# A change to a kernel

A Trainium2 kernel in raw Bass. Each change is traced through the code before it is run; then its result is given, and at the end why.

## The inputs

From the reference program:

~~~python
D_MODEL = 1024
BATCH = 1
SEQ = 256
DEPTH = 4
N_MIXERS = 3
PLE_DIM = 256
D_FF = 2816
EPS = 1e-6
HG_HEADS = 8
HG_DK = D_MODEL // HG_HEADS
HG_DV = D_MODEL // HG_HEADS
HG_CHUNK = 64
ML_HEADS = 4
ML_DQK = D_MODEL // 2 // ML_HEADS
ML_DV = D_MODEL // ML_HEADS
ML_CHUNK = 64
ML_GATE_CAP = 15.0
SW_HEADS = 16
SW_KV_HEADS = 4
SW_GROUP = SW_HEADS // SW_KV_HEADS
SW_HD = 64
WINDOW = 128
SW_BLOCK = 128
N_A = (DEPTH + 2) // 3
N_B = (DEPTH + 1) // 3
N_C = DEPTH // 3
DEPTH_2 = 1
HEAD_DIM = 64
BRANCH_WIDTH = D_MODEL // 2
A_GROUPS = ((128, 1), (512, 4), (2048, 16))
A_HEADS = BRANCH_WIDTH // HEAD_DIM
B_HEADS = BRANCH_WIDTH // HEAD_DIM
B_KV_HEADS = B_HEADS // 4
M_HEADS = 4
M_HEAD_DIM = BRANCH_WIDTH // M_HEADS
N_MEM = 256
GRID_W = 64
ROPE_THETA = 10000.0
Q_BLOCK = 128
NORM_EPS = 1e-6
NEG_INF = -1e30
N_BRANCHES = 3
A_QKV = 3 * len(A_GROUPS) * A_HEADS * HEAD_DIM
B_Q = B_HEADS * HEAD_DIM
B_KV = B_KV_HEADS * HEAD_DIM
M_Q = M_HEADS * M_HEAD_DIM
def setup_inputs(seed=0):
    out = dict(first_inputs(seed))
    for name, value in second_inputs(seed + 1).items():
        if name != "x":
            out[name + "_2"] = value
    return out
def setup_inputs(seed=0):
    import zlib
    import numpy as np
    out = dict(_drawn_inputs(seed))
    spreads = {}
    factors = {'hg_g_norm': 3.362,
     'ml_norm': 6.156,
     'sw_q_norm': 8.0,
     'sw_k_norm': 8.0,
     'sw_sinks': 117.573,
     'b_merge_2': 3.172,
     'q_norm_2': 3.883,
     'k_norm_2': 14.668,
     'g_mem_2': 9.524,
     'w_br_a_2': 3.67,
     'g_post_2': 5.481}
    for name, (base, spread) in spreads.items():
        noise = np.random.default_rng([zlib.crc32(name.encode()), seed]).standard_normal(out[name].shape)
        drawn = base * np.exp(spread * noise) if base else spread * noise
        out[name] = __import__('jax').numpy.asarray(drawn.astype(out[name].dtype))
    for name, factor in factors.items():
        out[name] = (out[name] * factor).astype(out[name].dtype)
    return out
~~~

## The kernel

This version passes the check below. Parts that the changes do not touch are left out, as marked.

~~~python
from contextlib import ExitStack
import numpy as np
import concourse.bass as bass
from concourse import mybir
F32 = mybir.dt.float32
F32R = mybir.dt.float32r
U8 = mybir.dt.uint8
ALU = mybir.AluOpType
ACT = mybir.ActivationFunctionType
AX_X = mybir.AxisListType.X
P = 128
T = 256
TB = T // P
D_MODEL = 1024
KC = D_MODEL // P
# ... lines 16 to 29 left out
HD = 64
# ... lines 31 to 35 left out
BRANCHES = (1, 2, 0)
UNIT = 2048
RAW = 4
SPLIT = 3
BANKS = 4
MO_HIDDEN = 6
HIDDEN_AT = 4352
LATE = (2, 3, 0, 1)
IDLE_STEPS = 12
KINDS = {
    "ffn": dict(units=HCH + STEPS, banks=HCH, norms=1, resid=KC, hidden=HCH, acc=1),
    "ple": dict(units=5, banks=4, norms=1, resid=KC, ple=1),
# ... lines 48 to 54 stand in the diff
def starts(phases):
    done, out = {}, []
    for kind, _ in phases:
        out.append(dict(done))
        for what, n in KINDS[kind].items():
# ... lines 60 to 62 left out
def columns_unit(w, cols):
    return w[:, cols].reshape(KC, P, 256).transpose(1, 0, 2).reshape(P, UNIT)
# ... lines 65 to 70 left out
def wide_units(w, cols):
    for r0 in (0, 512):
        yield w[r0:r0 + 512, cols].reshape(4, P, 512).transpose(1, 0, 2).reshape(P, UNIT)
def span(a, n=256):
    return np.arange(a, a + n)
# ... lines 76 to 128 left out
def second_units(a):
# ... lines 130 to 137 left out
    mg = ga + 3 * 512
# ... lines 139 to 147 left out
    for half in range(2):
        for part in range(2):
            for g in range(A_GROUPS):
                yield columns_unit(w, span(part * gh + g * 512 + 256 * half))
        first_two = [span(2 * gh + g * 512 + 256 * half) for g in range(2)]
        yield from wide_units(w, np.concatenate(first_two))
        yield columns_unit(w, span(2 * gh + 1024 + 256 * half))
    for br in BRANCHES:
        for u in range(2):
            cols = span(256 * u)
# ... lines 158 to 165 stand in the diff
        yield from wide_units(a["w_out_2"][0], span(512 * p, 512))
S_GAIN = 0
S_GPRE = S_GAIN + DEPTH * 4 * KC
S_GMEM = S_GPRE + KC
S_GPOST = S_GMEM + KC
S_LB = S_GPOST + KC
S_HGN = S_LB + DEPTH * KC
S_MLN = S_HGN + 2
S_BIF = S_MLN + KC
S_WIF = S_BIF + 2
# ... lines 176 to 183 stand in the diff
    def put(at, v):
        v = np.asarray(v).reshape(-1, P)
        s[:, at:at + v.shape[0]] = v.T
    put(S_GAIN, a["norm_gains"])
    put(S_GPRE, a["g_pre_2"])
    put(S_GMEM, a["g_mem_2"])
    put(S_GPOST, a["g_post_2"])
    put(S_LB, a["hg_lower_bounds"])
    put(S_HGN, a["hg_g_norm"])
    put(S_MLN, a["ml_norm"])
    s[0:4, S_BIF] = a["ml_b_if"][0, 0:4]
    s[0:4, S_BIF + 1] = a["ml_b_if"][0, 4:8]
    s[:, S_WIF:S_WIF + KC * 8] = a["ml_w_if"][0].reshape(KC, P, 8).transpose(1, 0, 2).reshape(P, KC * 8)
    for i, name in enumerate(("sw_q_norm", "sw_k_norm")):
        s[:, S_SWN + i] = np.tile(a[name][0], 2)
# ... lines 199 to 205 stand in the diff
NEG = -1e30
def twelve_bits(v):
    mantissa, exponent = np.frexp(v)
    return np.ldexp(np.round(mantissa * 4096.0) / 4096.0, exponent)
def residue_order():
    return np.arange(T).reshape(T // RES, RES).T.reshape(-1)
def constants():
    p = np.arange(P)
    ident = np.eye(P, dtype=np.float32)
# ... lines 215 to 217 left out
    rot = np.zeros((P, P), np.float32)
# ... lines 219 to 263 left out
def lay_out(inputs, phases):
# ... lines 265 to 268 left out
    weights = np.empty((n, P, UNIT), np.float32)
    for i, u in enumerate(weight_units(inputs, phases)):
        weights[i] = u
    assert i == n - 1
    out = {
        "x_t": feature_major(x[0]),
        "p_t": np.stack([feature_major(p[l, 0]) for l in range(DEPTH)]),
        "mem_t": feature_major(mem[0]),
# ... lines 277 to 286 stand in the diff
        def sb(name, shape, dt=F32):
            return ctx.enter_context(nc.sbuf_tensor(name, shape, dt))
        def sem(name):
            return ctx.enter_context(nc.semaphore(name))
        raw = sb("raw", [P, RAW, UNIT])
        w_hi = sb("w_hi", [P, SPLIT, UNIT], F32R)
        w_lo = sb("w_lo", [P, SPLIT, UNIT], F32R)
# ... lines 294 to 299 left out
        smalls = sb("smalls", [P, SMALLS])
        levels = sb("levels", [P, MASKED * HD], U8)
        rstd = sb("rstd", [P, T])
        rcol = sb("rcol", [P, 4])
# ... lines 304 to 309 left out
        S = sb("scratch", [P, 18176])
        ps = ctx.enter_context(nc.psum_tensor("ps", [P, 8, 512], F32))
        eps = sb("eps", [P, 1])
        EPSB = eps[:, 0:1]
        ident, ones, halves, causal, rot, rot32 = (common[:, i * P:(i + 1) * P] for i in range(6))
# ... lines 315 to 318 left out
        def chunks(at, n, t=T):
            return S[:, at:at + n * t].rearrange("p (c t) -> p c t", t=t)
# ... lines 321 to 326 left out
        weights_split = sem("weights_split")
        weights_used = sem("weights_used")
        bank_read = sem("bank_read")
        wide_block = sem("wide_block")
# ... lines 331 to 364 left out
        nphase = len(phases)
        def at(i, what):
            return begin[i].get(what, 0)
        def rcols(i):
            return sum(k not in ("ffn", "ple") for k, _ in phases[:i])
        def operands(i):
            trades = min(sum(k == "ple" for k, _ in phases[:i]), DEPTH - 1)
# ... lines 372 to 377 stand in the diff
            if j < MO_HIDDEN:
                return operands(i)[1][2][:, j if j < 4 else j + 2]
            return hidden[:, j - MO_HIDDEN]
        def both(parts):
# ... lines 382 to 389 left out
        def acc_bank(i, c):
            first = 4 if phases[i + 1][0] == "ple" else at(i + 1, "banks") % BANKS
# ... lines 392 to 411 left out
        FFN_T = [chunks(UNIT + T + 2 * T * i, 2) for i in range(2)]
# ... lines 413 to 415 left out
        PLE_T = chunks(2 * UNIT, KC)
        HG_F, HG_Q, HG_K = (chunks(i * UNIT, KC) for i in range(3))
        HG_V = S[:, 3 * UNIT:4 * UNIT].rearrange("p (b f) -> p b f", b=TB)
        HG_PQ, HG_SUFFIX = S[:, 4 * UNIT:5 * UNIT], S[:, 2 * UNIT:3 * UNIT]
        HG_TOTAL = [S[:, 0:UNIT]] + [S[:, 6 * UNIT - 2 * UNIT // w:6 * UNIT - UNIT // w] for w in LEVELS[1:]]
        HG_AT = S[:, 6 * UNIT:7 * UNIT].rearrange("p (g t) -> p g t", t=P)
        HG_OFF = S[:, 7 * UNIT:7 * UNIT + 1024].rearrange("p (h t) -> p h t", t=P)
        HG_SQ, HG_RS, HG_GATE = chunks(5 * UNIT, KC), chunks(4 * UNIT, KC), chunks(0, KC)
        LEVELS_IN = S[:, 13056:13056 + MASKED * HD]
        OUT = chunks(UNIT, KC)
# ... lines 426 to 428 left out
        ML_H = chunks(3 * UNIT, KC)
        ML_W = S[:, 4 * UNIT:4 * UNIT + ML_HEADS * 384].rearrange("p (h t) -> p h t", t=384)
        ML_GUARD = chunks(5 * UNIT, 4)
        ML_DEN = chunks(5 * UNIT + 1024, 4)
        ML_ROWS = chunks(6 * UNIT, 8)
        ML_T = chunks(0, KC)
# ... lines 435 to 448 left out
        SE_A = [(chunks(a, 6), chunks(a + 1536, 6), S[:, a + 3072:a + 4608].rearrange("p (b f) -> p b f", b=TB))
                for a in (7936, 0)]
        SE_O = chunks(4864, 12)
        SE_MSUM, SE_RMEM = S[:, 13568:13824], S[:, 13824:14080]
        SE_MEM, SE_MSQ = chunks(14080, KC), SQ
        SE_SQ = chunks(4 * UNIT, 6)
        SE_X = [chunks(12544 + i * 512, 2) for i in range(2)]
# ... lines 456 to 463 stand in the diff
        SE_POST = S[:, 17152:18176]
        SE_CONST = S[:, 16128:18176]
        COS, SIN, COS2, SIN2 = (SE_CONST[:, i * T:(i + 1) * T] for i in range(4))
        SE_MASK = SE_CONST[:, 1024:2048].rearrange("p (b k) -> p b k", b=TB)
# ... lines 468 to 479 left out
        def quad_groups(Q, K, V, pairs, window):
            out = []
            for quad in range(pairs):
                for n in range(TB):
                    k0 = P if window and n == 0 else 0
                    g = dict(slots=4, width=256, k0=k0, scale=HD ** -0.5, scores=[], values=[], quad=quad, n=n)
                    for hh in range(4):
                        r, slot = head_half(hh), (hh % 2) * 2 + hh // 2
# ... lines 488 to 531 left out
        def new_sems(tag, names):
            return {n: sem(f"{tag}_{n}") for n in names.split()}
        ATT = "scores bias exp probs turned pt out taken"
        own = []
        for i, (kind, _) in enumerate(phases):
# ... lines 537 to 543 stand in the diff
        def att_before(i, stage=0):
            g = 2 * SW_KV * sum(k == "sw" for k, _ in phases[:i])
            return g + sum((2, 4, 4, 4)[:stage])
        def memory_and_b():
            out = memory_groups() + quad_groups(SE_QB, SE_KB, SE_VB, 2, False)
# ... lines 549 to 551 left out
        def _(sp):
            half = UNIT // 2
            sp.dma_start(raw[:, 0, 0:half], weights[0][:, 0:half]).then_inc(first_full, 16)
            sp.dma_start(smalls[:], smalls_d).then_inc(x_loaded, 16)
            sp.dma_start(x[:, 0:4], x_t[:, 0:4]).then_inc(x_loaded, 16)
            sp.dma_start(raw[:, 0, half:], weights[0][:, half:]).then_inc(raw_full[0], 16)
# ... lines 558 to 568 left out
            for part in range(4):
                sp.wait_ge(out_ready, part + 1)
                b, cols = part % TB, slice(512 * (part // TB), 512 * (part // TB + 1))
# ... lines 572 to 574 left out
        def _(pool):
# ... lines 576 to 588 left out
            pool.dma_start(LEVELS_IN, c_levels).then_inc(consts_loaded, 16)
            pool.dma_start(SE_CONST, c_second).then_inc(second_consts, 16)
            for i, (kind, layer) in enumerate(phases):
                if kind == "ple":
                    pool.wait_ge(x_updated, KC * i)
                    pool.dma_start(PLE_P, p_t[layer]).then_inc(p_loaded, 16)
                elif kind == "hg":
                    pool.wait_ge(weights_used, at(i, "units") + 1)
                    nc.gpsimd.memset(HG_AT[HD:P, :, 0:HD], 0.0).then_inc(own[i]["blank"], 1)
                elif kind == "sw":
                    pool.wait_ge(x_updated, KC * (i + 1))
                    pool.dma_start(distances[:], c_swa).then_inc(phase_consts, 16)
                elif kind == "second":
                    pool.wait_ge(p_loaded, 16 * at(i, "ple"))
# ... lines 603 to 608 stand in the diff
        def _(pe):
            def passes(w, a, k, wc, ac, w_first):
                for wp, ap in ((w_hi, a[0]), (w_lo, a[0]), (w_hi, a[1])):
                    weight = wp[:, w, wc]
                    act = ap[:, k, ac]
                    yield (weight, act) if w_first else (act, weight)
            def project(n, e, a, operand_ready=None, by=1, ring=BANKS, besides={}, order=range(KC)):
                pe.wait_ge(weights_split, n + 1)
                pe.wait_ge(bank_read, e + 1 + BANKS - ring)
                for place, k in enumerate(order):
                    if place in besides:
                        besides[place]()
                    if operand_ready:
                        pe.wait_ge(operand_ready[0], operand_ready[1] + place // by + 1)
                    for half in range(2):
                        wc = slice(k * 256 + half * P, k * 256 + (half + 1) * P)
                        for j, (l, r) in enumerate(passes(n % SPLIT, a, k, wc, slice(0, T), True)):
                            last = nc.tensor.matmul(bank(e, ring)[:, half * T:(half + 1) * T], l, r,
                                                    start=(place == 0 and j == 0 and half == 0),
                                                    stop=(place == KC - 1 and j == 2), skip_group_check=True)
                last.then_inc(weights_used, 1)
            def project_tokens(n, e, a, ring=BANKS, besides={}):
                pe.wait_ge(weights_split, n + 1)
                pe.wait_ge(bank_read, e + 1 + BANKS - ring)
                for b in range(TB):
                    for k in range(KC):
                        if k % 2 == 0 and 4 * b + k // 2 in besides:
                            besides[4 * b + k // 2]()
                        wc = slice(k * 256, (k + 1) * 256)
# ... lines 638 to 641 left out
            def project_wide(n, e, a, part, ring=BANKS, besides={}, operand_ready=None):
                pe.wait_ge(weights_split, n + 1)
                for b in range(TB):
                    if part == 0:
                        pe.wait_ge(bank_read, e + b + 1 + BANKS - ring)
                    for place in range(4):
                        k = 4 * part + place
                        if 4 * b + place in besides:
                            besides[4 * b + place]()
                        if operand_ready and b == 0:
                            pe.wait_ge(operand_ready, k // 2 + 1)
                        wc = slice(512 * place, 512 * (place + 1))
                        for j, (l, r) in enumerate(passes(n % SPLIT, a, k, wc, slice(b * P, (b + 1) * P), False)):
                            last = nc.tensor.matmul(bank(e + b, ring), l, r, start=(k == 0 and j == 0),
                                                    stop=(k == KC - 1 and j == 2))
# ... lines 657 to 663 stand in the diff
                        pe.wait_ge(cleared[0], cleared[1] + cleared[2] * (c // 2))
                    for k in range(2):
                        wc = slice(k * D_MODEL + c * P, k * D_MODEL + (c + 1) * P)
                        for j, (l, r) in enumerate(passes(n % SPLIT, a, slot + k, wc, slice(0, T), True)):
# ... lines 668 to 675 stand in the diff
                    pe.wait_ge(consts_loaded, 16)
                if phases[i][0] == "ple":
                    pe.wait_ge(bank_read, at(i, "banks") + 4)
                pe.wait_ge(square_sum, i + 1)
                if phases[i + 1:i + 2] == [("second", 0)]:
                    pe.wait_ge(own[i + 1]["memsum"], 1)
                    nc.tensor.matmul(norm_bank(i)[:, T:2 * T], ones, SE_MSUM, start=True,
                                     stop=True).then_inc(own[i + 1]["memsums"], 1)
# ... lines 684 to 694 left out
            def ffn(i):
                n0, e0, h0 = at(i, "units"), at(i, "banks"), at(i, "hidden")
                x0 = KC * i
                def up(j, operand_ready=None, parts=False):
# ... lines 699 to 701 left out
                    for k in range(KC):
# ... lines 703 to 706 left out
                        for half in range(2):
                            wc = slice(k * 256 + half * P, k * 256 + (half + 1) * P)
# ... lines 709 to 714 left out
                def up_in_rows(j):
# ... lines 716 to 718 left out
                    for k in range(KC):
                        for half in range(2):
                            wc = slice(k * 256 + half * P, k * 256 + (half + 1) * P)
# ... lines 722 to 724 left out
                    for k in range(KC):
                        for half in range(2):
                            wc = slice(k * 256 + half * P, k * 256 + (half + 1) * P)
# ... lines 728 to 743 left out
                def first_down():
# ... lines 745 to 747 left out
                    for c in sorted(range(KC), key=last_up):
                        pe.wait_ge(bank_read, e0 + last_up(c) + 5)
                        for k in range(2):
                            wc = slice(k * D_MODEL + c * P, k * D_MODEL + (c + 1) * P)
                            last = into(c, n % SPLIT, wc, k, start=(k == 0), folded=False)
                    last.then_inc(weights_used, 1)
                def down(d):
# ... lines 755 to 761 left out
                    for c in range(c0 // P, c0 // P + 4):
                        for k in range(4):
                            wc = slice(k * 512 + c % 4 * P, k * 512 + (c % 4 + 1) * P)
# ... lines 765 to 1026 left out
            def attention(g0, groups, bufs):
                PR, PT = bufs
                def scores(g):
                    if g >= len(groups):
                        return
                    G = groups[g]
# ... lines 1033 to 1047 left out
                def turn(g):
                    G = groups[g]
# ... lines 1050 to 1068 left out
            def sw(i):
# ... lines 1070 to 1098 left out
                def w_out_part(u, chunks_):
# ... lines 1100 to 1103 left out
                    for k in chunks_:
                        if u == 0:
                            pe.wait_ge(mo_ready, 4 * rcols(i) + k // 2 + 1)
                        for half in range(2):
                            wc = slice(k * 256 + half * P, k * 256 + (half + 1) * P)
# ... lines 1109 to 1127 left out
            def second(i):
# ... lines 1129 to 1159 left out
                        nc.tensor.matmul(ps[:, 5 + p, 0:n * T], rot32, flat(SE_B[p]), start=True, stop=True).then_inc(m["rot"], 1)
# ... lines 1161 to 1163 left out
                first = memory_and_b()
                for G in first[2:]:
                    G["ready"] = (m["roped"], 3)
                for half in range(2):
# ... lines 1168 to 1171 left out
                    for u in range(9):
# ... lines 1173 to 1179 left out
                        if u == 7:
                            pe.wait_ge(m["roped"], 9 + 6 * half)
# ... lines 1182 to 1184 left out
                        turn(u)
                scores, turn, values = group_steps(att_before(i, 3), dilated_groups(1))
                for u in range(6):
                    project(n0 + 27 + u, e0 + 27 + u, XG, ring=2)
# ... lines 1189 to 1220 stand in the diff
            for i, (kind, _) in enumerate(phases):
                XG, MO = operands(i)
                {"ffn": ffn, "ple": ple, "hg": hg, "ml": ml, "sw": sw, "second": second}[kind](i)
        @block.scalar
        def _(act):
            def high(m):
# ... lines 1227 to 1229 left out
                if m >= SPLIT:
                    act.wait_ge(weights_used, m + 1 - SPLIT)
                nc.scalar.copy(w_hi[:, m % SPLIT, :], raw[:, m % RAW, :]).then_inc(weights_hi, 1)
            def norm(i, early, besides=None):
# ... lines 1234 to 1244 left out
                sums = norm_bank(i)[:, 0:T]
# ... lines 1246 to 1252 left out
            def link(ins):
                chain[0] += 1
                ins.then_inc(act_chain, 1)
                act.wait_ge(act_chain, chain[0])
            def ffn(i):
# ... lines 1258 to 1266 left out
                for j in range(HCH):
# ... lines 1268 to 1271 left out
                    gate = FFN_T[j % 2][:, 0]
# ... lines 1273 to 1286 left out
            def ple(i):
# ... lines 1288 to 1294 left out
                if to_second:
                    nc.scalar.activation(SE_RMEM, SE_RMEM, ACT.Exp, scale=-0.5).then_inc(own[i + 1]["memrs"], 1)
                    for u in range(4):
# ... lines 1298 to 1300 left out
                        pair = PLE_T[:, 2 * u:2 * u + 2]
# ... lines 1302 to 1324 left out
            def hg(i):
# ... lines 1326 to 1354 left out
                def copy_rectangles(l):
# ... lines 1356 to 1358 left out
                    A = ps[:, level_bank(l):level_bank(l) + 2, :].rearrange("p b (g t) -> p (b g) t", t=HD)
# ... lines 1360 to 1462 left out
            def group_steps(g0, groups):
                def exps(g):
                    if g >= len(groups):
                        return
                    G = groups[g]
# ... lines 1468 to 1484 left out
            def attention(g0, groups, bufs):
                PR, PT = bufs
                def exps(g):
                    if g >= len(groups):
                        return
                    G = groups[g]
# ... lines 1491 to 1502 left out
                def copies(g):
                    G = groups[g]
# ... lines 1505 to 1514 left out
            def sw(i):
# ... lines 1516 to 1523 left out
                def roots(p0, p1):
                    for p in range(p0, p1):
                        act.wait_ge(m["sums"], p + 1)
                        ins = nc.scalar.activation(
# ... lines 1528 to 1561 left out
            def second(i):
# ... lines 1563 to 1572 left out
                for p in range(3):
                    act.wait_ge(m["sums"], p + 1)
                    n = SE_B[p].shape[1]
                    ins = nc.scalar.activation(SE_SQ[:, 2 * p:2 * p + n].rearrange("p c t -> p (c t)"),
# ... lines 1577 to 1594 left out
                def fill(br):
# ... lines 1596 to 1598 left out
                    act.wait_ge(m["gated"], 2 * br + 2)
                    nc.scalar.copy(mo_hi[:, s:s + 4], SE_O[:, c:c + 4]).then_inc(m["mhi"], 1)
                for u in range(6):
# ... lines 1602 to 1604 left out
                    nc.scalar.activation(t, t, ACT.Silu).then_inc(m["gate"], 1)
                    copies(u)
                    exps(u + 1)
                    if u in (2, 4):
                        fill(u // 2 - 1)
                n, e = n0 + 33, e0 + 33
                xg_hi = operands(i)[0][0]
                for br in range(3):
# ... lines 1613 to 1633 stand in the diff
                        act.wait_ge(*((weights_used, n + 2 * p + 2) if b else (wide_block, w + p + 1)))
                        nc.scalar.activation(SE_YSQ[:, b, 512 * p:512 * (p + 1)], bank(e + 2 * p + b), ACT.Square,
                                             accum_out=SE_YSUM[:, b, p:p + 1]).then_inc(m["fsq"], 1)
                act.wait_ge(m["fin"], 1)
                nc.scalar.activation(SE_YR, SE_YR, ACT.Sqrt, bias=EPSB, scale=1.0 / D_MODEL).then_inc(m["frs"], 1)
# ... lines 1639 to 1642 left out
            nc.scalar.copy(w_hi[:, 0, 0:half], raw[:, 0, 0:half]).then_inc(first_hi, 1)
            act.wait_ge(raw_full[0], 16)
            nc.scalar.copy(w_hi[:, 0, half:], raw[:, 0, half:]).then_inc(weights_hi, 1)
# ... lines 1646 to 1651 left out
        def _(dve):
            chain = [0]
            def link(ins):
                chain[0] += 1
                ins.then_inc(dve_chain, 1)
                dve.wait_ge(dve_chain, chain[0])
            V = nc.vector
            def low(m):
                if m >= NU:
                    return
                dve.wait_ge(weights_hi, m + 1)
                V.tensor_tensor(w_lo[:, m % SPLIT, :], raw[:, m % RAW, :], w_hi[:, m % SPLIT, :].bitcast(F32),
                                ALU.subtract).then_inc(weights_split, 1)
            def row(v, n):
                return v.unsqueeze(1).broadcast_to([P, n, T])
            def pair(e, fixed=False):
                return (ps[:, e, :] if fixed else bank(e)).rearrange("p (c t) -> p c t", c=2)
# ... lines 1669 to 1681 left out
            def operand_parts(i):
                g = next_gain(i + 1)
                xg_hi, xg_lo, _ = operands(i + 1)[0]
# ... lines 1685 to 1694 left out
            def next_operand(i, c0, n, place=None):
# ... lines 1696 to 1699 left out
                xg_hi, xg_lo, _ = operands(i + 1)[0]
# ... lines 1701 to 1707 left out
            def scale(n, e, dst, ring=BANKS):
                dve.wait_ge(weights_used, n + 1)
                V.tensor_tensor(dst, pair(e % ring, True), row(rstd[:], 2), ALU.mult).then_inc(bank_read, 1)
            def scale_tokens(n, e, dst, col, ring=BANKS):
                dve.wait_ge(weights_used, n + 1)
                for b in range(TB):
                    ins = V.tensor_scalar(dst[:, b], pair(e % ring, True)[:, b], rcol[:, col + b:col + b + 1], None,
# ... lines 1715 to 1845 left out
                    V.tensor_scalar(mo_hi[:, c], SE_MEM[:, c], gain(S_GMEM, c), None, ALU.mult).then_inc(ready["memhi"], 1)
# ... lines 1847 to 1884 left out
            def hg(i):
# ... lines 1886 to 1922 left out
                def take_diagonal():
                    dve.wait_ge(m["diag"], 1)
                    dve.wait_ge(m["blank"], 1)
                    for t in range(2):
                        r = slice(t * HD, (t + 1) * HD)
                        A = ps[r, 2:4, :].rearrange("p b (g t) -> p (b g) t", t=HD)
# ... lines 1929 to 1931 left out
                def take(l):
# ... lines 1933 to 1935 left out
                    A = ps[:, level_bank(l):level_bank(l) + 2, :].rearrange("p b (g n w) -> p (b g) n w", n=HD // w, w=w)
# ... lines 1937 to 2140 left out
                    V.tensor_scalar(t[:, 4:4 + n], t[:, 0:n], -G["scale"], None, ALU.mult).then_inc(att["bias"], 1)
# ... lines 2142 to 2157 left out
                    V.tensor_copy(dst, ps[r, 7, 0:n * P].rearrange("p (c t) -> p c t", t=P)).then_inc(att["taken"], 1)
                return logits, probs, take
            def attention(g0, groups, bufs, out):
                PR = bufs[0]
                def logits(g):
                    if g >= len(groups):
                        return
                    G = groups[g]
# ... lines 2166 to 2176 left out
                    link(V.scalar_tensor_tensor(mx, sink, 1.0 / G["scale"], mx, ALU.mult, ALU.max))
                    V.scalar_tensor_tensor(sx, sink, 1.0 / G["scale"], mx, ALU.mult, ALU.subtract)
                    V.tensor_scalar(t[:, 4:4 + n], t[:, 0:n], -G["scale"], None, ALU.mult).then_inc(att["bias"], 1)
                def probs(g):
                    G = groups[g]
# ... lines 2182 to 2193 left out
                    V.tensor_copy(dst, ps[r, 6 + g % 2, 0:n * P].rearrange("p (c t) -> p c t", t=P)).then_inc(att["taken"], 1)
# ... lines 2195 to 2248 left out
            def second(i):
# ... lines 2250 to 2288 left out
                    V.tensor_tensor(dst, dst, SE_Z, ALU.add).then_inc(m["roped"], 1)
# ... lines 2290 to 2300 left out
                    V.tensor_tensor(v, v, Z[p], ALU.add).then_inc(m["roped"], 1)
# ... lines 2302 to 2343 left out
                def fill(br):
# ... lines 2345 to 2347 left out
                    V.tensor_tensor(mo_lo[:, s:s + 4], SE_O[:, c:c + 4], mo_hi[:, s:s + 4].bitcast(F32),
                                    ALU.subtract).then_inc(m["mlo"], 1)
                logits, probs, take = group_steps(att_before(i, 3), dilated_groups(1), place_a(1))
                for u in range(6):
# ... lines 2352 to 2357 left out
                    dve.wait_ge(m["gate"], u + 1)
                    V.tensor_tensor(SE_O[:, c:c + 2], SE_O[:, c:c + 2], t, ALU.mult).then_inc(m["gated"], 1)
                    probs(u + 1)
                    if u in (2, 4):
# ... lines 2362 to 2395 stand in the diff
                low(n + SPLIT)
                for p in range(2):
                    cols = slice(512 * p, 512 * (p + 1))
                    for b in range(TB):
                        dve.wait_ge(m["fsq"], 2 * p + b + 1)
                        if p and b:
                            V.tensor_reduce(SE_YR, SE_YSUM, AX_X, ALU.add).then_inc(m["fin"], 1)
                        V.tensor_tensor(SE_Y[:, b, cols], bank(e + 2 * p + b), SE_POST[:, cols],
                                        ALU.mult).then_inc(bank_read, 1)
                dve.wait_ge(m["frs"], 1)
                link(V.reciprocal(SE_YR, SE_YR))
                dve.wait_ge(bank_read, e + 3 + 5)
                for half in range(2):
                    dve.wait_ge(m["turned"], 2 * half + 2)
                    for b in range(TB):
                        y = SE_Y[:, b, 512 * half:512 * (half + 1)].rearrange("p (u f) -> p u f", u=2)
                        turned = ps[:, 4 + 2 * half:6 + 2 * half, b * T:(b + 1) * T]
# ... lines 2413 to 2418 left out
            V.tensor_tensor(w_lo[:, 0, 0:half], raw[:, 0, 0:half], w_hi[:, 0, 0:half].bitcast(F32),
                            ALU.subtract).then_inc(first_split, 1)
# ... lines 2421 to 2423 left out
            V.tensor_tensor(w_lo[:, 0, half:], raw[:, 0, half:], w_hi[:, 0, half:].bitcast(F32),
                            ALU.subtract).then_inc(weights_split, 1)
# ... lines 2426 to 2428 left out
                low(i)
            for i, (kind, _) in enumerate(phases):
                mo_hi, mo_lo, _ = operands(i)[1]
                {"ffn": ffn, "ple": ple, "hg": hg, "ml": ml, "sw": sw, "second": second}[kind](i)
# ... lines 2433 to 2439 stand in the diff
    nc = bacc.Bacc("TRN2", target_bir_lowering=False, num_devices=1)
    laid, arrays, args = lay_out(inputs, PHASES), {}, []
    for name in INS:
        a = laid[name]
# ... lines 2444 to 2449 left out
    tokens = np.empty((T, D_MODEL), np.float32)
    tokens[residue_order()] = got.transpose(1, 0, 2).reshape(T, D_MODEL)
    return tokens.reshape(1, T, D_MODEL)
~~~

## The check

Each version is built for the chip and then run in the instruction-level simulator with its race detector on. The run must end, and the outputs must be finite and agree with the reference within bounds. A version can fail by a data race, a semaphore race, a deadlock, NaN or inf, wrong values, a read of memory that it has not written, or a refusal by the build. The simulator fills memory that was never written with NaN and refuses most reads of bytes that still belong to an earlier tile.

## Change 1, to the kernel above

~~~diff
--- before.py
+++ after.py
@@ -48,7 +48,7 @@
     "hg": dict(units=20, banks=20, norms=1, resid=KC, hg=1, wide=2),
     "ml": dict(units=16, banks=16, norms=1, resid=KC, ml=1, wide=2),
     "sw": dict(units=10, banks=10, norms=1, resid=KC, sw=1),
-    "second": dict(units=55, banks=49, norms=1, resid=KC, second=1, wide=5),
+    "second": dict(units=55, banks=49, norms=1, resid=KC, second=1, wide=11),
 }
 PHASES = [(k, l) for l in range(DEPTH) for k in ("ffn", ("hg", "ml", "sw")[l % 3], "ffn", "ple")]
 PHASES.append(("second", 0))
@@ -158,8 +158,8 @@
             yield columns_unit(w, ga + 512 * br + (features[cols] if br == 1 else cols))
     for br in BRANCHES:
         name = ("w_br_a_2", "w_br_b_2", "w_br_m_2")[br]
-        for u in range(4):
-            yield columns_unit(w, span(mg + br * D_MODEL + 256 * u))
+        for p in range(2):
+            yield from wide_units(w, span(mg + br * D_MODEL + 512 * p, 512))
         for u in range(2):
             yield rows_unit(a[name][0][features] if br == 1 else a[name][0], 256 * u)
     for p in range(2):
@@ -176,8 +176,7 @@
 S_SWN = S_WIF + KC * 8
 S_SINK = S_SWN + 2
 S_BN = S_SINK + SW_HEADS
-S_BM = S_BN + 2
-SMALLS = S_BM + 3 * KC
+SMALLS = S_BN + 2
 def small_parameters(inputs):
     a = {k: np.asarray(v) for k, v in inputs.items()}
     s = np.zeros((P, SMALLS), np.float32)
@@ -199,7 +198,6 @@
     s[:, S_SINK:S_SINK + SW_HEADS] = a["sw_sinks"][0][None, :]
     for i, name in enumerate(("q_norm_2", "k_norm_2")):
         s[:, S_BN + i] = np.tile(a[name][0], 2)
-    put(S_BM, a["b_merge_2"])
     return s
 LEVELS = (1, 2, 4, 8, 16, 32, 64)
 MASKED = 4
@@ -277,10 +275,13 @@
         "weights": weights,
         "smalls": small_parameters(inputs),
         "post_rows": np.ascontiguousarray(np.broadcast_to(np.asarray(inputs["g_post_2"])[0][None, :], (P, D_MODEL))),
+        "merge_rows": np.ascontiguousarray(np.broadcast_to(
+            np.asarray(inputs["b_merge_2"]).reshape(3, D_MODEL)[list(BRANCHES)].reshape(1, 3 * D_MODEL),
+            (P, 3 * D_MODEL))),
     }
     out.update(constants())
     return out
-def build(nc, phases, x_t, p_t, mem_t, weights, smalls_d, post_rows, c_common, c_levels, c_swa, c_second, out):
+def build(nc, phases, x_t, p_t, mem_t, weights, smalls_d, post_rows, merge_rows, c_common, c_levels, c_swa, c_second, out):
     begin = starts(phases)
     NU = begin[-1]["units"]
     with ExitStack() as ctx:
@@ -372,6 +373,8 @@
             return (right, left) if trades % 2 else (left, right)
         def bank(e, ring=BANKS):
             return ps[:, e % ring, :]
+        def turned_part(q):
+            return ps[:, 4 + q, :].rearrange("p (c t) -> p c t", c=4)
         def pair_of(e, ring=BANKS):
             return bank(e, ring).rearrange("p (c t) -> p c t", c=2)
         def hidden_parts(i, j):
@@ -456,8 +459,9 @@
         SE_Z = chunks(13568, 2)
         SE_P, SE_PT = S[:, 14080:15104], S[:, 15104:16128]
         SE_GATE = SE_X
-        SE_GATES = chunks(7936, KC)
-        SE_MERGED = chunks(0, KC)
+        SE_GATES = S[:, 7936:9984].rearrange("p (b f) -> p b f", b=TB)
+        SE_MERGED = S[:, 0:2048].rearrange("p (b f) -> p b f", b=TB)
+        SE_BIAS = [S[:, a:a + D_MODEL] for a in (10240, 11264, 14080)]
         SE_Y = S[:, 2048:4096].rearrange("p (b f) -> p b f", b=TB)
         SE_YSQ = S[:, 5 * UNIT:6 * UNIT].rearrange("p (b f) -> p b f", b=TB)
         SE_YSUM, SE_YR = tiny[:, 0:4].rearrange("p (b u) -> p b u", b=TB), tiny[:, 8:10]
@@ -537,7 +541,7 @@
             names = {"hg": "lbdiff lbexp sig forget qsilu qk blank diag level masked copied o sq sums logs rs gate prod",
                      "ml": "wif gates lin soft row cols ucol bcast arg exp scores w num den guard gexp nrm h sq ss sums rs done gate prod",
                      "sw": "sq sums rs qk",
-                     "second": "xfinal memhi memready memsq memsum memsums memrs memcols sq sums rs x rot swapped roped gate gated mhi mlo merge merged high low post fsq fin frs turned vturn rows"
+                     "second": "xfinal memhi memready memsq memsum memsums memrs memcols sq sums rs x rot swapped roped gate gated mhi mlo merge merged high low post fsq fin frs turned vturn rows biases lastbias mturn"
                      }.get(kind, "")
             own.append(new_sems(f"{kind}{i}", names) if names else {})
         att = new_sems("att", ATT)
@@ -603,6 +607,10 @@
                     pool.wait_ge(x_updated, KC * max(i - 1, 1))
                     pool.dma_start(SE_MEM, mem_t).then_inc(p_loaded, 16)
                     swap_halves(i)
+                    pool.wait_ge(att["taken"], att_before(i, 3))
+                    pool.dma_start(S[:, 10240:12288], merge_rows[:, 0:2 * D_MODEL]).then_inc(own[i]["biases"], 16)
+                    pool.wait_ge(att["taken"], att_before(i, 4))
+                    pool.dma_start(SE_BIAS[2], merge_rows[:, 2 * D_MODEL:]).then_inc(own[i]["lastbias"], 16)
                     pool.wait_ge(own[i]["merged"], 1)
                     pool.dma_start(SE_POST, post_rows).then_inc(own[i]["post"], 16)
         @block.tensor
@@ -657,7 +665,7 @@
                     if part == 1 and b == 0:
                         last.then_inc(wide_block, 1)
                 last.then_inc(weights_used, 1)
-            def rows(n, a, slot, first, last_unit, cleared=None, finished=None):
+            def rows(n, a, slot, first, last_unit, cleared=None):
                 pe.wait_ge(weights_split, n + 1)
                 for c in range(KC):
                     if cleared and c % 2 == 0:
@@ -668,8 +676,24 @@
                             last = nc.tensor.matmul(ps[:, 4 + c // 2, (c % 2) * T:(c % 2 + 1) * T], l, r,
                                                     start=(first and k == 0 and j == 0 and c % 2 == 0),
                                                     stop=(last_unit and k == 1 and j == 2), skip_group_check=True)
-                    if finished and c % 2 and c < KC - 1:
-                        last.then_inc(finished, 1)
+                last.then_inc(weights_used, 1)
+            def token_rows(n, a, slot, part, cleared=None, finished=None, behind={}):
+                pe.wait_ge(weights_split, n + 1)
+                for b in range(TB):
+                    for p in range(2):
+                        if cleared:
+                            pe.wait_ge(cleared[0], cleared[1] + 2 * b + p)
+                        for k in range(2):
+                            wc = slice(k * D_MODEL + 512 * p, k * D_MODEL + 512 * (p + 1))
+                            for j, (l, r) in enumerate(passes(n % SPLIT, a, slot + 2 * part + k, wc,
+                                                              slice(b * P, (b + 1) * P), False)):
+                                last = nc.tensor.matmul(ps[:, 4 + 2 * b + p, :], l, r,
+                                                        start=(part == 0 and k == 0 and j == 0),
+                                                        stop=(part == 1 and k == 1 and j == 2))
+                        if finished and 2 * b + p < 3:
+                            last.then_inc(finished, 1)
+                        if 2 * b + p in behind:
+                            behind[2 * b + p]()
                 last.then_inc(weights_used, 1)
             def norm_sums(i):
                 if i == 0:
@@ -1189,32 +1213,57 @@
                     values(u - 1)
                     scores(u + 1)
                     turn(u)
+                def turn_merged(q):
+                    b, p = q // 2, q % 2
+                    pe.wait_ge(m["merged"], 8 + q + 1)
+                    for c in range(4):
+                        f = 512 * p + c * P
+                        last = nc.tensor.transpose(ps[:, 4 + q, c * P:(c + 1) * P], SE_MERGED[:, b, f:f + P], ident)
+                    last.then_inc(m["mturn"], 1)
                 n, e = n0 + 33, e0 + 33
                 pe.wait_ge(att["bias"], att_before(i, 4))
                 for br in range(3):
-                    for u in range(4):
-                        if br == 0 and u == 1:
-                            pe.wait_ge(bank_read, e0 + 33 + 4)
-                        project(n + u, e + u, XG)
+                    clear = {4: lambda: pe.wait_ge(bank_read, e0 + 33 + 4)} if br == 0 else {}
+                    for p in range(2):
+                        project_wide(n + 2 * p, e + 2 * p, XG, 0, besides={} if p else clear)
+                        project_wide(n + 2 * p + 1, e + 2 * p, XG, 1)
                     if br == 0:
                         banks_clear(att_before(i, 4))
                     pe.wait_ge(m["mlo"], br + 1)
-                    rows(n + 4, MO, 4 * (br % 2), True, False, cleared=(m["merged"], 4 * br - 3, 1) if br else None)
-                    rows(n + 5, MO, 4 * (br % 2) + 2, False, True, finished=m["rows"])
+                    token_rows(n + 4, MO, 4 * (br % 2), 0, cleared=(m["merged"], 4 * br - 3) if br else None)
+                    token_rows(n + 5, MO, 4 * (br % 2), 1, finished=m["rows"],
+                               behind={2: lambda: turn_merged(0)} if br == 2 else {})
                     n, e = n + 6, e + 4
-                def turn_x(u):
-                    pe.wait_ge(m["merged"], 9 + u)
+                turn_merged(1)
+                pe.wait_ge(weights_split, n + 1)
+                for b in range(TB):
+                    pe.wait_ge(bank_read, e + b + 1)
+                    pe.wait_ge(m["high"], 2 * b + 1)
+                    tokens = slice(b * P, (b + 1) * P)
+                    for k in range(4):
+                        for j, w in enumerate((w_hi, w_lo)):
+                            nc.tensor.matmul(bank(e + b), XG[0][:, k, tokens], w[:, n % SPLIT, 512 * k:512 * (k + 1)],
+                                             start=(k == 0 and j == 0), stop=False)
+                    if b == 0:
+                        turn_merged(2)
+                    pe.wait_ge(m["low"], 2 * b + 1)
+                    for k in range(4):
+                        last = nc.tensor.matmul(bank(e + b), XG[1][:, k, tokens], w_hi[:, n % SPLIT, 512 * k:512 * (k + 1)],
+                                                start=False, stop=False)
+                    if b == 0:
+                        turn_merged(3)
+                last.then_inc(weights_used, 1)
+                project_wide(n + 1, e, XG, 1, besides={0: lambda: pe.wait_ge(m["low"], 2),
+                                                       4: lambda: pe.wait_ge(m["low"], 4)})
+                project_wide(n + 2, e + 2, XG, 0)
+                project_wide(n + 3, e + 2, XG, 1)
+                for u in range(4):
+                    pe.wait_ge(m["low"], u + 1)
                     for c in (2 * u, 2 * u + 1):
                         for b in range(TB):
                             cols = slice(b * T + c % 2 * P, b * T + (c % 2 + 1) * P)
                             last = nc.tensor.transpose(ps[:, 4 + u, cols], token_order(x[:, c])[:, b], ident)
                     last.then_inc(m["turned"], 1)
-                project_wide(n, e, XG, 0, operand_ready=m["low"], besides={1: lambda: turn_x(0), 2: lambda: turn_x(1)})
-                project_wide(n + 1, e, XG, 1, operand_ready=m["low"])
-                project_wide(n + 2, e + 2, XG, 0)
-                project_wide(n + 3, e + 2, XG, 1)
-                turn_x(2)
-                turn_x(3)
             pe.wait_ge(idle_operand, 1)
             for _ in range(IDLE_STEPS):
                 nc.tensor.matmul(ps[:, 7, 0:T], rstd[:, 0:P], rstd[:], start=True, stop=True)
@@ -1613,21 +1662,20 @@
                     for u in range(4):
                         high(n + u + SPLIT)
                         act.wait_ge(bank_read, e + u + 5)
-                        for c in (2 * u, 2 * u + 1):
-                            b = S_BM + 8 * BRANCHES[br] + c
-                            ins = nc.scalar.activation(SE_GATES[:, c], SE_GATES[:, c], ACT.Sigmoid, bias=smalls[:, b:b + 1])
-                        ins.then_inc(m["merge"], 1)
+                        t = SE_GATES[:, u % 2, 512 * (u // 2):512 * (u // 2 + 1)]
+                        nc.scalar.activation(t, t, ACT.Sigmoid).then_inc(m["merge"], 1)
                         if br == 1 and u == 0:
                             fill(2)
                     high(n + 4 + SPLIT)
                     if br == 2:
-                        for u in range(4):
-                            act.wait_ge(m["merged"], 8 + u + 1)
-                            nc.scalar.copy(xg_hi[:, 2 * u:2 * u + 2], SE_MERGED[:, 2 * u:2 * u + 2]).then_inc(m["high"], 1)
+                        for q in range(4):
+                            act.wait_ge(m["mturn"], q + 1)
+                            part = xg_hi[:, 4 * (q % 2):4 * (q % 2) + 4, q // 2 * P:(q // 2 + 1) * P]
+                            nc.scalar.copy(part, turned_part(q)).then_inc(m["high"], 1)
                     high(n + 5 + SPLIT)
                     n, e = n + 6, e + 4
                 nc.scalar.activation(tiny[:, 90:91], EPSB, ACT.Sqrt)
-                w = at(i, "wide") + 3
+                w = at(i, "wide") + 9
                 high(n + SPLIT)
                 for p in range(2):
                     for b in range(TB):
@@ -2362,34 +2410,46 @@
                         fill(u // 2 - 1)
                 n, e = n0 + 33, e0 + 33
                 xg_hi, xg_lo, _ = operands(i)[0]
-                def merged_low(u):
-                    dve.wait_ge(m["high"], u + 1)
-                    V.tensor_tensor(xg_lo[:, 2 * u:2 * u + 2], SE_MERGED[:, 2 * u:2 * u + 2],
-                                    xg_hi[:, 2 * u:2 * u + 2].bitcast(F32), ALU.subtract).then_inc(m["low"], 1)
+                def merged_low(q):
+                    cols, tokens = slice(4 * (q % 2), 4 * (q % 2) + 4), slice(q // 2 * P, (q // 2 + 1) * P)
+                    dve.wait_ge(m["high"], q + 1)
+                    V.tensor_tensor(xg_lo[:, cols, tokens], turned_part(q), xg_hi[:, cols, tokens].bitcast(F32),
+                                    ALU.subtract).then_inc(m["low"], 1)
+                def gate_scaled(br, p, b):
+                    cols = slice(512 * p, 512 * (p + 1))
+                    if br:
+                        dve.wait_ge(m["merged"], 4 * (br - 1) + 2 * b + p + 1)
+                    dve.wait_ge(m["lastbias" if br == 2 else "biases"], 16)
+                    dve.wait_ge(*((weights_used, n + 2 * p + 2) if b else (wide_block, at(i, "wide") + 3 + 2 * br + p + 1)))
+                    V.scalar_tensor_tensor(SE_GATES[:, b, cols], bank(e + 2 * p + b), rcol[:, b:b + 1], SE_BIAS[br][:, cols],
+                                           ALU.mult, ALU.add).then_inc(bank_read, 1)
                 for br in range(3):
-                    for u in range(4):
-                        low(n + u + SPLIT)
-                        if br:
-                            dve.wait_ge(m["merged"], 4 * (br - 1) + u + 1)
-                        scale(n + u, e + u, SE_GATES[:, 2 * u:2 * u + 2])
-                        if br == 1 and u == 0:
+                    for p in range(2):
+                        low(n + 2 * p + SPLIT)
+                        gate_scaled(br, p, 0)
+                        if br == 1 and p == 0:
                             fill(2)
+                        gate_scaled(br, p, 1)
+                        low(n + 2 * p + 1 + SPLIT)
                     if br < 2:
                         low(n + 4 + SPLIT)
-                    for u in range(4):
-                        t, two = SE_GATES[:, 2 * u:2 * u + 2], SE_MERGED[:, 2 * u:2 * u + 2]
-                        dve.wait_ge(m["merge"], 4 * br + u + 1)
-                        dve.wait_ge(*((m["rows"], 3 * br + u + 1) if u < 3 else (weights_used, n + 6)))
+                    for q in range(4):
+                        b, p = q // 2, q % 2
+                        t, two = (v[:, b, 512 * p:512 * (p + 1)] for v in (SE_GATES, SE_MERGED))
+                        dve.wait_ge(m["merge"], 4 * br + 2 * p + b + 1)
+                        dve.wait_ge(*((m["rows"], 3 * br + q + 1) if q < 3 else (weights_used, n + 6)))
                         if br == 0:
-                            V.tensor_tensor(two, t, pair(4 + u, True), ALU.mult).then_inc(m["merged"], 1)
+                            V.tensor_tensor(two, t, ps[:, 4 + q, :], ALU.mult).then_inc(m["merged"], 1)
                         else:
-                            link(V.tensor_tensor(t, t, pair(4 + u, True), ALU.mult))
+                            link(V.tensor_tensor(t, t, ps[:, 4 + q, :], ALU.mult))
                             V.tensor_tensor(two, two, t, ALU.add).then_inc(m["merged"], 1)
-                        if br == 2 and u:
-                            merged_low(u - 1)
+                        if br == 2 and q == 2:
+                            merged_low(0)
                     if br == 2:
+                        merged_low(1)
+                        low(n + 4 + SPLIT)
+                        merged_low(2)
                         merged_low(3)
-                        low(n + 4 + SPLIT)
                     low(n + 5 + SPLIT)
                     n, e = n + 6, e + 4
                 dve.wait_ge(m["post"], 16)
@@ -2433,7 +2493,7 @@
             if phases[-1][0] != "second":
                 link(V.memset(eps[:], EPS))
                 V.memset(eps[:], EPS).then_inc(out_ready, 4)
-INS = ["x_t", "p_t", "mem_t", "weights", "smalls", "post_rows", "c_common", "c_levels", "c_swa", "c_second"]
+INS = ["x_t", "p_t", "mem_t", "weights", "smalls", "post_rows", "merge_rows", "c_common", "c_levels", "c_swa", "c_second"]
 def kernel(**inputs):
     import concourse.bacc as bacc
     from concourse.bass_utils import run_bass_kernel_spmd
~~~

### Trace

1. Hunks in order.
   - `wide` for "second" goes from 5 to 11.
   - Merge-gate weights become wide units, two per 512 columns.
   - `S_BM` leaves `smalls`; `merge_rows` enters as a DRAM input and in `INS`.
   - `turned_part(q)` views bank 4+q as four 128-column chunks.
   - `SE_GATES` and `SE_MERGED` become token-major. `SE_BIAS` sits at 10240, 11264 and 14080.
   - Semaphores `biases`, `lastbias` and `mturn` are added, with two pool DMAs.
   - PE gets `token_rows` and `turn_merged`, an open-coded first output unit, and x transposes moved last.
   - ACT uses Sigmoid without bias and copies XG from PSUM.
   - DVE gets `gate_scaled`, a new `merged_low` and reordered `low` calls.

2. Counts. Units: 33 + 3·6 + 4 = 55. Banks: 33 + 3·4 + 4 = 49. Wide blocks: 3 earlier + 3·2 + 2 = 11. The final ACT base is `at(i, "wide") + 9`, since 3+6 blocks come first. `gate_scaled` waits at+3+2br+p+1: at+4 for (br 0, p 0), at+9 for (2, 1). `project_wide` increments once per part 1, so these agree.

3. Layouts. `wide_units` gives four K chunks of 512 columns, and `wc = 512*place` reads them. Units n+2p and n+2p+1 follow the generator. `token_rows` reads `k*1024 + 512*p` from a rows unit (2×1024) with operand slot+2·part+k; the old calls used slot and slot+2. Bias rows are permuted by `list(BRANCHES)` and indexed by sequential br, matching the old `8 * BRANCHES[br]`. `build` arguments follow the order of `INS`.

4. Can gate banks collide at branch 0? If HCH = 2816/256 = 11, bank totals before "second" are 8·11 + 4·4 + 2·20 + 16 + 10 = 170. Then e = 203, bank 3, then 0, 1, 2. Ring-2 projections used banks 0 and 1. The `clear` hook at key 4 fires at b=1, place 0, before the first write to bank 0, and waits `bank_read` e0+37, meaning unit bank e0+32 is read. Bank 3 is written first after the same `att["bias"]` wait as before. Closed.

5. Gate order. DVE reads (p,b) = (0,0), (0,1), (1,0), (1,1), which are banks e..e+3. ACT at u waits `bank_read` e+u+5 and activates `[u%2, 512*(u//2)]`, that is b=u%2, p=u//2. `merge` becomes 4br+2p+b+1, exactly DVE's wait. For u=2 this is b 0, p 1, value 3. The in-place tile matches.

6. Does weight staging deadlock? DVE per branch: low(n+3), gate(0,0), gate(0,1), low(n+4), low(n+5), gate(1,0), gate(1,1), low(n+6). ACT: high(n+3) needs `weights_used` n+1, then `bank_read` e+5; high(n+4) needs n+2, and so on. low(n+4) needs ACT's u=1, which needs e+5 from gate(0,0), already issued. low(n+5) needs high(n+5) after e+6 from gate(0,1), also earlier. high(n+5) also needs unit n+2 used, whose split predates the branch. low(n+6) follows gate(1,1). `fill(2)` on DVE follows gate(1,0,0), which supplies the e+5 that ACT needs before its own fill. No cycle.

7. `token_rows` uses bank 4+2b+p = 4+q. For br=1, `cleared` waits merged 1+q, and the prior branch raises q+1 after reading that bank. `rows` rises for q=0..2, to 3br+q+1; q=3 uses `weights_used` n+6. Each bank holds one group; `first_mm` clears the bank, as the Trainium skill's PSUM page says, so two-pass accumulation across separate banks is sound.

8. Merged transposes. `behind={2: ...}` calls `turn_merged(0)` after `rows` has risen for q=2, and waits merged 9, needing only rows 7. Bank 4's read precedes merged 9. Inside the function `last` is local, so the enclosing `last` stays a token matmul. DVE then does q=1, q=2 and `merged_low(0)`, which needs high 1, hence `mturn` 1: available. q=3 needs PE's end of `token_rows`, which does not wait for `low`.

9. Remaining turns. `turn_merged(1)` waits merged 10. PE's open-coded unit needs `weights_split` n+1; low(old n+6) was issued before. b=0 waits high 1, turns q=2 on merged 11, waits low 1, turns q=3 on merged 12. b=1 waits high 3, then low 3. k 0..3 at token block b is part q=2b, so 2b+1 is right. Unit n+1 uses k 4..7, part 2b+1: hooks wait low 2 and low 4. DVE places low(old n+7) after `merged_low(1)`, whose `mturn` 2 precedes that unit. ACT issued its high beforehand. No hang follows.

10. Is XG overwritten while read? `xg_hi` is written after `mturn` 1, and PE has finished all gate projections by then, because matmuls complete in program order (the Trainium skill's TensorE page). `xg_lo` follows `high`. Shapes: [128, 4, 128] both sides. DVE has one PSUM input and one SBUF input, so the operand rule holds.

11. Could PSUM banks 4–7 conflict? Per bank: DVE product, PE turn (merged), ACT copy (`mturn`), DVE subtract (`high`), PE x turn (`low` u+1), DVE final (`turned`). Each handover has a semaphore. The open groups in bank(e) and bank(e+1) are elsewhere.

12. Bias DMAs. 10240:12288 lies in `SE_A` at 7936..12544; the wait is `taken` at att_before(i,3). The next set is at 0..4608, so the last dilated half does not overlap. 14080:15104 is `SE_P`, released by `taken` at att_before(i,4). `SE_YSQ` reuses 10240:12288, but ACT writes it after branch 2, and bias 1 is consumed in branch 1. DVE waits 16 on distinct semaphores. The assignment of halves to `SE_A` and the take lines are left out; nothing printed contradicts them.

13. `rcol[:, b:b+1]` replaces `rstd`. Its columns are produced in left-out lines; columns 0 and 1 for x cannot be confirmed. Token order is consistent: b·128 slices feed both gates (from XG) and rows (from MO), and the final x uses `token_order`. Removal of `finished` from `rows` affects only the printed caller.

14. SBUF use falls by 24 columns in `smalls`. The final `weights_used` and `wide_block` waits match step 2.

15. No fault follows from the printed lines. The riskiest access is ACT's copy over XG from banks 4–7 during the output projection; `act.wait_ge(m["mturn"], q + 1)` and PE's `high`/`low` waits close it. The remaining doubt is the unseen `rcol` columns and attention buffers. The forecast is a pass.

Verdict before the run: it passes the check (chance of passing: 83 in 100).

### Result

The version passed the check.

## Why change 1 passed

A near version failed with a semaphore race:

~~~text
SemaphoreRace: DVE (I-24592) waits for semaphore $242 second16_biases >= 32, which can be met by Pool (I-214) (incremented it to 16), Pool (I-215) (incremented it to 32) and also by Pool (I-215) (incremented it to 32), Pool (I-217) (incremented it to 48): on hardware the wait may pass after either.
~~~

From that version to this one:

~~~diff
--- before.py
+++ after.py
@@ -542,5 +542,5 @@
                      "ml": "wif gates lin soft row cols ucol bcast arg exp scores w num den guard gexp nrm h sq ss sums rs done gate prod",
                      "sw": "sq sums rs qk",
-                     "second": "xfinal memhi memready memsq memsum memsums memrs memcols sq sums rs x rot swapped roped gate gated mhi mlo merge merged high low post fsq fin frs turned vturn rows biases mturn"
+                     "second": "xfinal memhi memready memsq memsum memsums memrs memcols sq sums rs x rot swapped roped gate gated mhi mlo merge merged high low post fsq fin frs turned vturn rows biases lastbias mturn"
                      }.get(kind, "")
             own.append(new_sems(f"{kind}{i}", names) if names else {})
@@ -609,8 +609,7 @@
                     swap_halves(i)
                     pool.wait_ge(att["taken"], att_before(i, 3))
-                    for br in range(3):
-                        if br == 2:
-                            pool.wait_ge(att["taken"], att_before(i, 4))
-                        pool.dma_start(SE_BIAS[br], merge_rows[:, br * D_MODEL:(br + 1) * D_MODEL]).then_inc(own[i]["biases"], 16)
+                    pool.dma_start(S[:, 10240:12288], merge_rows[:, 0:2 * D_MODEL]).then_inc(own[i]["biases"], 16)
+                    pool.wait_ge(att["taken"], att_before(i, 4))
+                    pool.dma_start(SE_BIAS[2], merge_rows[:, 2 * D_MODEL:]).then_inc(own[i]["lastbias"], 16)
                     pool.wait_ge(own[i]["merged"], 1)
                     pool.dma_start(SE_POST, post_rows).then_inc(own[i]["post"], 16)
@@ -2421,5 +2420,5 @@
                     if br:
                         dve.wait_ge(m["merged"], 4 * (br - 1) + 2 * b + p + 1)
-                    dve.wait_ge(m["biases"], 48 if br == 2 else 32)
+                    dve.wait_ge(m["lastbias" if br == 2 else "biases"], 16)
                     dve.wait_ge(*((weights_used, n + 2 * p + 2) if b else (wide_block, at(i, "wide") + 3 + 2 * br + p + 1)))
                     V.scalar_tensor_tensor(SE_GATES[:, b, cols], bank(e + 2 * p + b), rcol[:, b:b + 1], SE_BIAS[br][:, cols],
@@ -2448,7 +2447,8 @@
                             merged_low(0)
                     if br == 2:
-                        for q in range(1, 4):
-                            merged_low(q)
+                        merged_low(1)
                         low(n + 4 + SPLIT)
+                        merged_low(2)
+                        merged_low(3)
                     low(n + 5 + SPLIT)
                     n, e = n + 6, e + 4
~~~

The likeliest break is the arrival of the bias rows, whose three vectors DVE reads in three successive branches. The passing code loads the first two vectors with one DMA into `S[:, 10240:12288]`, which spans `SE_BIAS[0]` and `SE_BIAS[1]`. That DMA alone increments `biases`. The third goes to `SE_BIAS[2]` and alone increments `lastbias`. DVE waits 16 on `m["lastbias" if br == 2 else "biases"]`, so each wait can be met in one way only.

The near version issued three DMAs on `biases` and waited `48 if br == 2 else 32`. The message shows 32 reached by I-214 and I-215, or by I-215 and I-217. I-217 is likely the third transfer. Its only printed gate, `pool.wait_ge(att["taken"], att_before(i, 4))`, does not wait for the first two transfers, nor for DVE to have passed its wait of 32. A count of 32 therefore did not prove that the first vector had landed.

The deciding rule is in the message. The Trainium skill's DMA page supports it: the completions of DMAs are not ordered among themselves, and one in-flight DMA's completions can fill another's count, so it advises one semaphore per in-flight slot. The wait for 48 needed all three increments and is not what the message blames.

On a chip. No chip run of this version is shown, and a pass in the simulator leaves that open.

The trace in hindsight. Step 12 decided it with "DVE waits 16 on distinct semaphores", though it did not say that each semaphore has exactly one DMA, nor what sharing would do. Step 4's "HCH = 2816/256 = 11" is a wrong guess at a definition that is left out: HCH is 2816/128 = 22, so the total is 258 and e = 291; eight ffn phases contribute 8·HCH, a multiple of 4, so bank 3 for the first gate unit holds for any HCH. Steps 12 and 13 rested on left-out attention and `rcol` lines. The pass settles in the simulator the doubts over the buffers and the two `rcol` columns. Step 15 named the XG copy as riskiest, while the near run points at the bias DMAs.

To carry over. When a change adds several DMAs that a consumer awaits in part, check that each wait's value can be reached by one set of DMAs only; a partial count on a semaphore shared with a later, unordered DMA does not show which transfers landed.
